# A change to a kernel

A Trainium2 kernel in Tile for eight cores. Each change is traced through the code before it is run; then its result is given, and at the end why.

## The inputs

From the reference program:

~~~python
D_MODEL = 2048
BATCH = 1
SEQ = 256
DEPTH = 2
GRID_W = 64
CTX_LEN = 256
N_EVEN = (DEPTH + 1) // 2
N_ODD = DEPTH // 2
HG_HEADS = 8
HG_DK = 128
HG_DV = 128
HG_WIDTH = HG_HEADS * HG_DK
SG_GROUPS = 8
SG_CH = 128
SG_WIDTH = SG_GROUPS * SG_CH
SG_CHUNK = 128
FT_GROUPS = 4
IN_SIZES = (HG_WIDTH, HG_WIDTH, HG_WIDTH, HG_WIDTH, HG_WIDTH, SG_WIDTH, SG_WIDTH)
IN_WIDTH = sum(IN_SIZES)
IN_SPLITS = tuple(int(s) for s in np.cumsum(IN_SIZES)[:-1])
HG_STATE_COLS = 3 * HG_WIDTH
MIX_WIDTH = HG_WIDTH + SG_WIDTH
D_FF = 4 * D_MODEL
N_MOD = 6
EPS = 1e-6
kernel_name = "hybrid_hgrn2_gmlp_fnet_flow_block"
_first_inputs = setup_float32
_narrow_inputs = setup_float32
~~~

The reference program's inputs, by name, type and shape, before any split over the cores:

~~~text
x: bfloat16 [1, 256, 2048]
c: bfloat16 [1, 2048]
ctx: bfloat16 [1, 256, 2048]
c_ctx: bfloat16 [2048]
w_ada: bfloat16 [2, 2048, 12288]
b_ada: bfloat16 [2, 12288]
norm_gain: bfloat16 [2, 4, 2048]
w_in: bfloat16 [1, 2048, 7168]
w_out: bfloat16 [1, 2048, 2048]
lb_raw: bfloat16 [2, 3, 1024]
hg_norm_gain: bfloat16 [1, 1024]
sg_w: bfloat16 [1, 8, 128, 128]
sg_b: bfloat16 [1, 8, 128]
sg_ln_gain: bfloat16 [1, 1024]
sg_ln_bias: bfloat16 [1, 1024]
w_fourier: bfloat16 [1, 2048, 2048]
w_mlp_in: bfloat16 [2, 2048, 8192]
w_mlp_out: bfloat16 [2, 8192, 2048]
~~~

## The kernel

This version passes the check below. Parts that the changes do not touch are left out, as marked.

~~~python
import numpy as np
import ml_dtypes
from concourse import mybir
import concourse.bass as bass
BF = mybir.dt.bfloat16
F32 = mybir.dt.float32
ACT = mybir.ActivationFunctionType
ALU = mybir.AluOpType
AX = mybir.AxisListType
GROUPS = [list(range(8))]
D = 2048
KT = 16
EPS = 1e-6
HALVES = 2
TC = 16
GELU_C = 1.5957691216057308
# ... lines 17 to 23 left out
def _tables():
    r = np.arange(128)[:, None]
    t = np.arange(128)[None, :]
    mt = np.zeros((128, 2, 9, 128), np.float32)
    mask = np.zeros((128, 2, 8, 128), np.float32)
# ... lines 29 to 33 left out
    for l in range(7):
# ... lines 35 to 39 left out
        same = (s // (2 * L)) == (t // (2 * L))
# ... lines 41 to 43 left out
        mask[:, 1, l] = same & sr & (~tr)
    mask[:, 0, 7] = s == t
    mask[:, 1, 7] = s == t
    dd = np.arange(512)[:, None]
    ff = np.arange(512)[None, :]
    ang = 2 * np.pi * ((dd * ff) % 512) / 512
    cd = np.zeros((4, 128, 2, 2, 256), np.float64)
    cos = (np.cos(ang) / np.sqrt(512)).reshape(4, 128, 2, 256)
    sin = (np.sin(ang) / np.sqrt(512)).reshape(4, 128, 2, 256)
    cd[:, :, :, 0] = cos
    cd[:, :, :, 1] = sin
    cd = cd.transpose(1, 2, 0, 3, 4)
    a = np.arange(256)
    ang2 = 2 * np.pi * ((a[:, None] * a[None, :]) % 256) / 256
# ... lines 58 to 64 stand in the diff
    def __call__(self, out, in_, parts=2):
        step = out.shape[1] // parts
        for i in range(parts):
            sl = slice(i * step, i * step + step)
            self.one(out[:, sl], in_[:, sl])
    def one(self, out, in_):
        inst = self.eng.dma_start(out=out, in_=in_).ins
        if len(self.done) >= self.depth:
            self.tc.add_manual_dep(
                inst, self.done[-self.depth].name,
                mybir.DependencyInfo(mybir.DependencyClass.Sync, mybir.DependencyReason.DATA),
                reason="bounded bulk loads",
            )
        self.done.append(inst)
def kernel(tc, ins, outs):
    nc = tc.nc
    V, S, PE, SP, PL = nc.vector, nc.scalar, nc.tensor, nc.sync, nc.gpsimd
    out = outs[0]
    mt_np, mask_np, cd_np, cl_np, id_np = _tables()
    mt_d = nc.inline_tensor(mt_np, "mt_tab")
# ... lines 85 to 89 left out
    cp = tc.sbuf_pool(name="const", bufs=1)
    wp = tc.sbuf_pool(name="weights", bufs=1)
    sp_ = tc.sbuf_pool(name="work", bufs=1)
    pp = tc.psum_pool(name="ps", bufs=1)
    with cp as cpool, wp as wpool, sp_ as work, pp as psum:
        def ct(shape, dt, name):
            return cpool.tile(shape, dt, name=name, tag=name)
        def wt(shape, dt, name, tag=None, bufs=1):
            return work.tile(shape, dt, name=name, tag=tag or name, bufs=bufs)
        def bank(name, dt=F32):
            return psum.tile([128, 512 if dt == F32 else 1024], dt, name=name, tag="bank", bufs=7)
# ... lines 101 to 107 stand in the diff
        S.dma_start(out=crow[0:16, :], in_=ins["c"][0, :].rearrange("(k p) -> k p", p=128))
        S.dma_start(out=crow[16:32, :], in_=ins["c_ctx"][:].rearrange("(k p) -> k p", p=128))
        ident = ct([128, 128], BF, "ident")
        S.dma_start(out=ident[:], in_=id_d[:, :])
        pid_a = nc.scalar.partition_id()
        lbrow = ct([6, 128], BF, "lbrow")
        S.dma_start(out=lbrow[:], in_=ins["lb_raw"][:, :, bass.ds(pid_a * 128, 128)].rearrange("d l c -> (d l) c"))
        grow = ct([128, 128], BF, "grow")
        S.dma_start(out=grow[:], in_=ins["norm_gain"][:, :, :].rearrange("l i (k p) -> (l i k) p", p=128))
        brow = ct([96, 2, 128], BF, "brow")
        S.dma_start(out=brow[:], in_=ins["b_ada"][:, :].rearrange("l (k p) -> k l p", p=128))
        wada = ins["w_ada"]
        ada = {}
        def load_ada(l, j):
            src = wada[l].rearrange("(k p) n -> p k n", p=128)
            ada[l, j] = [ring([128, 8, 256], f"ada{l}_{j}_{g}") for g in range(2)]
            for g in range(2):
                bulk(ada[l, j][g][:], src[:, 8 * g:8 * g + 8, bass.ds(pid_s * 256 + j * D, 256)])
        toks = {"x": [], "ctx": []}
# ... lines 127 to 136 left out
        load_toks("ctx", 1)
        vrow = ct([3, 128], BF, "vrow")
        PL.dma_start(out=vrow[0:1, :], in_=ins["hg_norm_gain"][0:1, bass.ds(pid_p * 128, 128)])
        PL.dma_start(out=vrow[1:2, :], in_=ins["sg_ln_gain"][0:1, bass.ds(pid_p * 128, 128)])
        PL.dma_start(out=vrow[2:3, :], in_=ins["sg_ln_bias"][0:1, bass.ds(pid_p * 128, 128)])
        sgb = ct([128, 128], BF, "sgb")
        PL.dma_start(out=sgb[:], in_=ins["sg_b"][0][bass.ds(pid_p, 1), :].broadcast_to([128, 128]))
        sgw = ct([128, 128], BF, "sgw")
        PL.dma_start(out=sgw[:], in_=ins["sg_w"][0][bass.ds(pid_p, 1), :, :].rearrange("g t s -> (g t) s"))
        xown = wt([HALVES * TC, D], BF, "xown", tag="s4", bufs=6)
        for hf in range(HALVES):
            PL.dma_start(out=xown[hf * TC:hf * TC + TC, :], in_=ins["x"][0][bass.ds(pid_p * TC + 128 * hf, TC), :])
        win_src = ins["w_in"][0].rearrange("(k p) (q c) -> p k q c", p=128, q=7)
        win = {}
# ... lines 151 to 162 stand in the diff
        load_win(5)
        load_win(4)
        wo = [ring([128, D], f"wo{k}") for k in range(2)]
        for k in range(2):
            bulk(wo[k][:], ins["w_out"][0][bass.ds(pid_s * 128 + 1024 * k, 128), :])
        for j in (2, 3, 4):
            load_ada(0, j)
        def load_w1(l):
            t = [ring([128, 2, 1024], f"w1_{l}_{c}") for c in range(8)]
            src = ins["w_mlp_in"][l].rearrange("(k p) n -> p k n", p=128)
            for c in range(8):
                bulk(t[c][:], src[:, 2 * c:2 * c + 2, :])
            return t
        def load_w2(l):
            t = [ring([128, D], f"w2_{l}_{c}") for c in range(8)]
            for c in range(8):
                bulk(t[c][:], ins["w_mlp_out"][l, c * 128:c * 128 + 128, :])
            return t
        w1 = {0: load_w1(0)}
        load_ada(0, 5)
        w2 = {0: load_w2(0)}
        for j in (0, 1, 2):
            load_ada(1, j)
        cd = ring([128, 4, 512], "cd")
# ... lines 187 to 199 stand in the diff
        V.memset(onesH[:], 1.0 / 128)
        ones1 = ct([128, 128], BF, "ones1")
        V.memset(ones1[:], 1.0)
        onesF = ct([128, 128], F32, "onesF")
        V.memset(onesF[:], 1.0)
        epst = ct([128, 1], F32, "epst")
        V.memset(epst[:], EPS)
        def rsqrt(dst, src, scale=1.0):
            S.activation(dst, src, ACT.Sqrt, bias=epst[:, 0:1], scale=scale)
            V.reciprocal(dst, dst)
        lanes = iter(range(100))
        def exchange(dst, src, pattern, kind):
            with tc.collective(replica_groups=GROUPS, shared_outs=[dst], sems=1, stream=f"x{next(lanes)}") as cc:
                n = cc.remote_dma_broadcast_einops(dst, src, remote_sem=cc.sems[0], **{kind: pattern})
                cc.wait_inc(cc.sems[0], n, acquire=[dst])
        def gemv(l, js, nv):
            p = small(f"ps_ada{l}_{js[0]}")
            nm = len(js)
            pv = p[:, 0:nm * 2 * nv].rearrange("p (j n v) -> p j n v", j=nm, n=2)
            for ji, j in enumerate(js):
                for n in range(2):
                    for k in range(KT):
                        PE.matmul(pv[:, ji, n, :], lhsT=ada[l, j][k // 8][:, k % 8, n * 128:n * 128 + 128], rhs=cs[:, k, 0:nv], start=(k == 0), stop=(k == KT - 1))
            mine = ct([128, nm, 2, nv], F32, f"mine{l}_{js[0]}")
            V.tensor_copy(mine[:].rearrange("p j n v -> p (j n v)"), p[:, 0:nm * 2 * nv])
            allm = ct([128, 8, nm, 2, nv], F32, f"allm{l}_{js[0]}")
            exchange(allm[:].rearrange("p r j n v -> p r (j n v)"), mine[:].rearrange("p j n v -> p (j n v)"), "R p f -> S p R f", "repeat")
            def finish():
                full = ct([128, nv, nm, KT], F32, f"mod{l}_{js[0]}")
                for v in range(nv):
                    for ji, j in enumerate(js):
                        V.tensor_tensor(full[:, v, ji, :].rearrange("p (r n) -> p r n", r=8), allm[:, :, ji, :, v], bada[:, l, j, :].rearrange("p (r n) -> p r n", r=8), ALU.add)
                return full
# ... lines 233 to 239 stand in the diff
        PE.transpose(psb[:, 32:38], lbrow[:], ident[0:6, 0:6])
        sqj = wt([128, D], BF, "sqj", tag="s4", bufs=6)
        sqv = wt([128, D], BF, "sqv", tag="s4", bufs=6)
        st = {}
        diag = {}
        for nm in ("x", "ctx"):
            st[nm] = ct([128, 2], F32, f"st_{nm}")
            diag[nm] = ct([128, 2, 128], BF, f"diag_{nm}")
        def stat(nm, a):
            if a == 0:
                S.activation(sqj[:], toks[nm][0][:], ACT.Square, accum_out=st[nm][:, 0:1])
            else:
                V.scalar_tensor_tensor(sqv[:], toks[nm][1][:], 1.0, toks[nm][1][:], ALU.mult, ALU.mult, accum_out=st[nm][:, 1:2])
        def mk_diag(nm):
            rsqrt(st[nm][:], st[nm][:], 1.0 / D)
            for a in range(2):
                V.tensor_scalar(diag[nm][:, a, :], ident[:], st[nm][:, a:a + 1], None, ALU.mult)
# ... lines 257 to 271 left out
        for d_ in range(2):
# ... lines 273 to 276 left out
        lb = ct([128, 2, 128], F32, "lb")
        om = ct([128, 2, 128], F32, "om")
        V.tensor_copy(lb[:].rearrange("p d c -> p (d c)"), psl[:, 0:256])
        V.tensor_scalar(om[:].rearrange("p d c -> p (d c)"), psl[:, 0:256], -1.0, 1.0, ALU.mult, ALU.add)
        PE.transpose(psb[:, 128:256], grow[:], ident[:])
        PE.transpose(psb[:, 256:352], brow[:, 0, :], ident[0:96, 0:96])
        PE.transpose(psb[:, 384:480], brow[:, 1, :], ident[0:96, 0:96])
        gain = ct([128, 2, 4, KT], F32, "gain")
        V.tensor_copy(gain[:].rearrange("p l i k -> p (l i k)"), psb[:, 128:256])
        bada = ct([128, 2, 6, KT], F32, "bada")
        V.tensor_copy(bada[:, 0].rearrange("p i k -> p (i k)"), psb[:, 256:352])
        V.tensor_copy(bada[:, 1].rearrange("p i k -> p (i k)"), psb[:, 384:480])
        fin01 = gemv(0, (0, 1), 2)
        stat("x", 1)
        mk_diag("x")
        stat("ctx", 0)
        m01 = fin01()
# ... lines 294 to 355 stand in the diff
        S.activation(th[:, 0, :], zQG[:, 0:256], ACT.Tanh, scale=0.5)
        S.mul(qg[:, 0, :], zQG[:, 0:256], 0.5 * 128.0 ** -0.5)
        V.scalar_tensor_tensor(qT[:], th[:, 0, :], 1.0, qg[:, 0, :], ALU.add, ALU.mult)
        pk = bank("ps_k", BF)
        for d_ in range(2):
            for a in range(2):
# ... lines 362 to 378 stand in the diff
                    S.activation(E[:, d_, c0:c0 + 4, a * 128:a * 128 + 128], p[:].rearrange("p (l t) -> p l t", l=4), ACT.Exp)
                if c0:
                    edge = 127 if d_ == 0 else 128
                    V.tensor_copy(esc[:, d_:d_ + 1], E[:, d_, 7, edge:edge + 1])
# ... lines 383 to 389 stand in the diff
        S.activation(ests[:].rearrange("p d t -> p (d t)"), p[:, 0:256], ACT.Exp)
        for d_ in range(2):
# ... lines 392 to 414 stand in the diff
                i = 0
                for st_, slot in seq:
                    for part in (lhi, llo):
                        PE.matmul(pwv[:, a, d_, :], lhsT=st_, rhs=part[:, slot, d_, :], start=(i == 0), stop=(i == n - 1))
# ... lines 419 to 455 stand in the diff
                    p = bank("ps_sc")
                    for l in range(4):
                        lv = 4 * hb + l
                        if lv < 7:
                            lh, rh = KP[:, d_, lv, ts], QP[:, d_, lv, ts]
                        else:
# ... lines 462 to 479 stand in the diff
        lvar = wt([128, 2], F32, "lvar")
        V.tensor_tensor(lvar[:], lsum[:, 0, :], lsum[:, 0, :], ALU.mult)
        V.tensor_tensor(lvar[:], lsum[:, 1, :], lvar[:], ALU.subtract)
        V.tensor_scalar(lvar[:], lvar[:], 0.0, None, ALU.max)
        rsqrt(lvar[:], lvar[:])
# ... lines 485 to 505 stand in the diff
            t = ct([128, KT], F32, f"{nm}{l}")
            V.tensor_tensor(t[:], ap, gain[:, l, gi, :], ALU.mult)
            return t
        def ffn_mods(l, shift, scale):
            Af[l] = ct([128, KT], F32, f"Af{l}")
            pre_scale(Af[l][:], l, 2, scale)
# ... lines 512 to 550 stand in the diff
            snd = wt([128, 8, KT, TC], BF, f"snd{nm}{hf}", tag="s4", bufs=6)
            for n4 in range(4):
                p = bank(f"ps_p{nm}")
                for n in range(4):
                    nt = 4 * n4 + n
                    for k in range(nk):
                        PE.matmul(p[:, n * 128:n * 128 + 128], lhsT=lhs_of(k, nt), rhs=rhs_of(k), start=(k == 0), stop=(k == nk - 1))
                src = p[:].rearrange("p (n s t) -> p n s t", n=4, s=8)
                dst = snd[:, :, 4 * n4:4 * n4 + 4, :].rearrange("p s n t -> p n s t")
                if n4 % 2:
                    S.copy(dst, src)
                else:
                    V.tensor_copy(dst, src)
# ... lines 564 to 581 left out
        def chain(hf, rcv, GP, nm, pre=None, send=None):
            ps_ = bank(f"ps_s{nm}")
            for r in range(8):
                PE.matmul(ps_[:, 0:KT * TC], lhsT=ident[:], rhs=rcv[hf][:, r, :], start=(r == 0), stop=(r == 7))
            mix = ps_[:, 0:KT * TC].rearrange("p (k t) -> p k t", k=KT)
            y = wt([128, KT, TC], F32, f"y{nm}{hf}", tag="y", bufs=2)
            V.tensor_tensor(y[:], mix, bt(GP()), ALU.mult)
            r = yield from rms(mix, f"a{nm}{hf}")
            V.tensor_tensor(y[:], y[:], bk(r[:]), ALU.mult)
            if pre is None:
                xb = wt([128, KT, TC], BF, f"xb{hf}", tag="h", bufs=2)
                V.tensor_tensor(xb[:], xres[hf][:], y[:], ALU.add)
                yield
                yield from send(hf, xb)
                return
            V.tensor_tensor(xres[hf][:], xres[hf][:], y[:], ALU.add)
            A, B = pre()
            z = wt([128, KT, TC], F32, f"z{nm}{hf}", tag="y", bufs=2)
            V.tensor_tensor(z[:], xres[hf][:], bt(A), ALU.mult)
            r = yield from rms(xres[hf][:], f"b{nm}{hf}")
            V.tensor_tensor(z[:], z[:], bk(r[:]), ALU.mult)
            h = wt([128, KT, TC], BF, f"h{nm}{hf}", tag="h", bufs=2)
            V.tensor_tensor(h[:], z[:], bt(B), ALU.add)
            send(hf, h)
        def gather_to(dst, nm):
            def send(hf, h):
                ag = wt([128, 8, KT, TC], BF, f"ag{nm}{hf}", tag="t9", bufs=3)
                exchange(ag[:].rearrange("p r k t -> p r (k t)"), h[:].rearrange("p k t -> p (k t)"), "R p f -> S p R f", "repeat")
                dst[hf] = ag
            return send
        def up(l, hf, ag, act):
            act[hf] = wt([128, 8, 128], BF, f"act{l}{hf}", tag="s2", bufs=8)
            for f4 in range(2):
                p = bank(f"ps_u{l}")
                for f in range(4):
                    ft = 4 * f4 + f
                    for k in range(KT):
                        PE.matmul(p[:, f * 128:f * 128 + 128].rearrange("p (r t) -> p r t", r=8), lhsT=w1[l][k // 2][:, k % 2, ft * 128:ft * 128 + 128], rhs=ag[hf][:, :, k, :], start=(k == 0), stop=(k == KT - 1))
                    if f == 3:
                        S.activation(act[hf][:, 4 * f4:4 * f4 + 4, :].rearrange("p f t -> p (f t)"), p[:], ACT.Relu)
                        a_ = act[hf][:, 4 * f4:4 * f4 + 4, :].rearrange("p f t -> p (f t)")
                        V.tensor_tensor(a_, a_, p[:], ALU.mult)
                    yield
        def down(l, hf, act, out):
            return partial(hf, 8, lambda k, nt: w2[l][k][:, nt * 128:nt * 128 + 128], lambda k: act[hf][:, k, :], f"m{l}", out)
        def run(*gens):
            gens = list(gens)
            while gens:
                for g in list(gens):
                    if next(g, gens) is gens:
                        gens.remove(g)
# ... lines 633 to 643 stand in the diff
            run(down(l, 0, act, rcv))
            u1 = up(l, 1, ag, act)
            c0 = None
            steps(u1, 4)
            if between:
                between()
            steps(u1, 1)
            c0 = chain(0, rcv, GP, f"m{l}", pre, send)
            steps(c0, 1)
            steps(u1, 1)
            steps(c0, 1)
            run(u1)
            d1 = down(l, 1, act, rcv)
            steps(d1, 1)
            run(c0)
            run(d1)
            if after:
                after()
            run(chain(1, rcv, GP, f"m{l}", pre, send))
# ... lines 663 to 669 stand in the diff
            f02 = gemv(1, (0, 1, 2), 1)
            m5 = f5()
            GPf[0] = post_gain(0, 3, m5[:, 0, 0, :], "GPf")
            m02 = f02()
            m1["A"] = ct([128, KT], F32, "A1")
            pre_scale(m1["A"][:], 1, 0, m02[:, 0, 1, :])
            m1["B"] = m02[:, 0, 0, :]
            GPm[1] = post_gain(1, 1, m02[:, 0, 2, :], "GPm")
        def mods1b():
            m35 = gemv(1, (3, 4, 5), 1)()
            GPf[1] = post_gain(1, 3, m35[:, 0, 2, :], "GPf")
            ffn_mods(1, m35[:, 0, 0, :], m35[:, 0, 1, :])
        fgat = {}
        def send_fourier(hf, h):
            hs = wt([128, 4, 2, 4, TC], BF, f"hs{hf}", tag="hs", bufs=2)
            for j in range(2):
                V.tensor_copy(hs[:, :, j], h[:].rearrange("p (g k) t -> p g k t", g=4))
            fgat[hf] = wt([128, 8, 4, TC], BF, f"fg{hf}", tag="fgat", bufs=2)
            exchange(fgat[hf][:].rearrange("p r k t -> p r (k t)"), hs[:].rearrange("p g j k t -> p (g j) (k t)"), "R p S f -> S p R f", "rearrange")
        tcs = wt([128, 2, 512], BF, "tcs")
        def chan_dft(hf):
            gk = wt([128, 4, 8, TC], BF, f"gk{hf}", tag="gk", bufs=2)
            V.tensor_copy(gk[:].rearrange("p k r t -> p r k t"), fgat[hf][:])
            p = bank("ps_f1")
# ... lines 694 to 700 stand in the diff
        for f in range(2):
            p = bank("ps_f2")
            i = 0
            for a in range(2):
                for c in range(2):
                    PE.matmul(p[:, 0:256], lhsT=tcs[:, a, c * 256 + f * 128:c * 256 + f * 128 + 128], rhs=cl[:, a, c, :], start=(i == 0), stop=(i == 3))
                    i += 1
            if f:
                S.copy(yT[:, f, :], p[:, 0:256])
            else:
                V.tensor_copy(yT[:, f, :], p[:, 0:256])
# ... lines 712 to 718 stand in the diff
                p = bank("ps_fin", BF)
                for k in range(8):
                    PE.transpose(p[0:TC, k * 128:k * 128 + 128], xb[:, 8 * k8 + k, :], ident[:])
                if k8:
                    S.copy(xo[:, 1024:2048], p[0:TC, :])
                else:
                    V.tensor_copy(xo[:, 0:1024], p[0:TC, :])
            fin = wt([128, D], BF, f"fin{hf}", tag="s4", bufs=6)
            exchange(fin[:], xo[:], "R p c -> S (R p) c", "repeat")
            SP.dma_start(out=out[0, 128 * hf:128 * hf + 128, :], in_=fin[:])
            yield
        mlp_block(1, agg, lambda: GPf[1][:], None, send_out, None, None)
        late.__exit__(None, None, None)
~~~

## The check

Each version is built for the chip and then run in the instruction-level simulator with its race detector on. The run must end, and the outputs must be finite and agree with the reference within bounds. A version can fail by a data race, a semaphore race, a deadlock, NaN or inf, wrong values, a read of memory that it has not written, or a refusal by the build. The simulator fills memory that was never written with NaN and refuses most reads of bytes that still belong to an earlier tile. Tile gives a tile its slot at its first write; tiles of one tag take their slots in the order in which the code first writes them, while other ready work may be reordered; a deadlock over slots is found when the kernel is built.

## Change 1, to the kernel above

~~~diff
--- before.py
+++ after.py
@@ -58,7 +58,7 @@
     cl = np.stack([np.cos(ang2) / 16.0, -np.sin(ang2) / 16.0], axis=1)
     cl = cl.reshape(2, 128, 2, 256).transpose(1, 0, 2, 3)
     bf = ml_dtypes.bfloat16
-    return [np.ascontiguousarray(v).astype(bf) for v in (mt.reshape(128, -1), mask.reshape(128, -1), cd.reshape(128, -1), cl.reshape(128, -1), np.eye(128, dtype=np.float32))]
+    return [np.ascontiguousarray(v).astype(bf) for v in (np.concatenate([mt[:, :, 0:8].reshape(128, -1), mt[:, :, 8].reshape(128, -1)], axis=1), mask.reshape(128, -1), cd.reshape(128, -1), cl.reshape(128, -1), np.eye(128, dtype=np.float32))]
 class _Pieces:
     def __init__(self, tc, eng, depth):
         self.tc, self.eng, self.depth, self.done = tc, eng, depth, []
@@ -101,7 +101,7 @@
         def small(name):
             return psum.tile([128, 512], F32, name=name, tag="small", bufs=1)
         bulk = _Pieces(tc, SP, 4)
-        NRING = 23
+        NRING = 25
         def ring(shape, name):
             return wpool.tile(shape, BF, name=name, tag="ring", bufs=NRING)
         crow = ct([32, 128], BF, "crow")
@@ -151,12 +151,14 @@
         def load_win(q):
             win[q] = ring([128, KT, 128], f"win{q}")
             bulk(win[q][:], win_src[:, :, q, bass.ds(pid_s * 128, 128)])
-        mt = ct([128, 2, 9, 128], BF, "mt")
-        mask = ct([128, 2, 8, 128], BF, "mask")
+        mt = ring([128, 2, 8, 128], "mt")
+        mts = ct([128, 2, 128], BF, "mts")
+        mask = ring([128, 2, 8, 128], "mask")
         load_win(0)
         load_win(1)
         load_win(3)
-        bulk(mt[:].rearrange("p a b c -> p (a b c)"), mt_d[:, :])
+        bulk(mt[:].rearrange("p a b c -> p (a b c)"), mt_d[:, 0:2048])
+        bulk(mts[:].rearrange("p a c -> p (a c)"), mt_d[:, 2048:2304], 1)
         load_win(2)
         load_win(6)
         bulk(mask[:].rearrange("p a b c -> p (a b c)"), mask_d[:, :])
@@ -187,13 +189,6 @@
         cl = ct([128, 2, 2, 256], BF, "cl")
         bulk(cd[:].rearrange("p a b -> p (a b)"), cd_d[:, bass.ds((pid_s % 2) * 2048, 2048)])
         bulk(cl[:].rearrange("p a b c -> p (a b c)"), cl_d[:, :])
-        wf = [ring([128, D], f"wf{k}") for k in range(2)]
-        for k in range(2):
-            bulk(wf[k][:], ins["w_fourier"][0, k * 128:k * 128 + 128, :])
-        for j in (3, 4, 5):
-            load_ada(1, j)
-        w1[1] = load_w1(1)
-        w2[1] = load_w2(1)
         onesD = ct([128, 128], BF, "onesD")
         V.memset(onesD[:], 1.0 / D)
         onesH = ct([128, 1], BF, "onesH")
@@ -233,7 +228,7 @@
             return finish
         def pre_scale(dst, l, gi, scale_ap):
             V.scalar_tensor_tensor(dst, scale_ap, 1.0, gain[:, l, gi, :], ALU.add, ALU.mult)
-        first = tc.manual_schedule(engines={mybir.EngineType.Activation, mybir.EngineType.DVE})
+        first = tc.manual_schedule(engines={mybir.EngineType.Activation, mybir.EngineType.DVE, mybir.EngineType.PE})
         first.__enter__()
         psb = psum.tile([128, 1024], BF, name="ps_cb", tag="bank", bufs=7)
         PE.transpose(psb[:, 0:32], crow[:], ident[0:32, 0:32])
@@ -294,62 +289,71 @@
         A0 = ct([128, 2, KT], F32, "A0")
         for v in range(2):
             pre_scale(A0[:, v, :], 0, 0, m01[:, v, 1, :])
-        hT = {}
-        for v, nm in ((0, "x"), (1, "ctx")):
-            hT[nm] = wt([128, KT, 256], BF, f"hT_{nm}", tag="t9", bufs=3)
-            for k2 in range(KT // 2):
-                if v == 0 and k2 == 4:
-                    stat("ctx", 1)
-                if v == 0 and k2 == 7:
-                    mk_diag("ctx")
-                p = bank(f"ps_t{nm}")
-                for k in range(2):
-                    for a in range(2):
-                        kk_ = 2 * k2 + k
-                        PE.matmul(p[:, k * 256 + a * 128:k * 256 + a * 128 + 128], lhsT=toks[nm][a][:, kk_ * 128:kk_ * 128 + 128], rhs=diag[nm][:, a, :], start=True, stop=True)
-                k = 2 * k2
-                S.activation(hT[nm][:, k, :], p[:, 0:256], ACT.Identity, bias=m01[:, v, 0, k:k + 1], scale=A0[:, v, k:k + 1])
-                k = k + 1
-                V.tensor_scalar(hT[nm][:, k, :], p[:, 256:512], A0[:, v, k:k + 1], m01[:, v, 0, k:k + 1], ALU.mult, ALU.add)
+        hT = {nm: wt([128, KT, 256], BF, f"hT_{nm}", tag="t9", bufs=3) for nm in ("x", "ctx")}
         xT, cT = hT["x"], hT["ctx"]
-        first.__exit__(None, None, None)
-        early = tc.manual_schedule(engines={mybir.EngineType.Activation})
-        early.__enter__()
+        def turn(nm, k2):
+            v = 0 if nm == "x" else 1
+            p = bank(f"ps_t{nm}")
+            for k in range(2):
+                for a in range(2):
+                    kk_ = 2 * k2 + k
+                    PE.matmul(p[:, k * 256 + a * 128:k * 256 + a * 128 + 128], lhsT=toks[nm][a][:, kk_ * 128:kk_ * 128 + 128], rhs=diag[nm][:, a, :], start=True, stop=True)
+            k = 2 * k2
+            S.activation(hT[nm][:, k, :], p[:, 0:256], ACT.Identity, bias=m01[:, v, 0, k:k + 1], scale=A0[:, v, k:k + 1])
+            k = k + 1
+            V.tensor_scalar(hT[nm][:, k, :], p[:, 256:512], A0[:, v, k:k + 1], m01[:, v, 0, k:k + 1], ALU.mult, ALU.add)
         def z_tok(dst, src, q, a):
             for k in range(KT):
                 PE.matmul(dst, lhsT=src[:, k, a * 128:a * 128 + 128], rhs=win[q][:, k, :], start=(k == 0), stop=(k == KT - 1))
         def z_chan(dst, q):
             for k in range(KT):
                 PE.matmul(dst, lhsT=win[q][:, k, :], rhs=xT[:, k, :], start=(k == 0), stop=(k == KT - 1))
+        def z_f(nm, d_, a):
+            z_tok(zF[nm][:, (2 * a + d_) * 128:(2 * a + d_) * 128 + 128], hT[nm], d_, a)
+        for k2 in range(KT // 2):
+            if k2 == 4:
+                stat("ctx", 1)
+            if k2 == 7:
+                mk_diag("ctx")
+            turn("x", k2)
         zF = {}
-        for nm, src in (("x", xT), ("c", cT)):
-            zF[nm] = bank(f"zF{nm}")
-            for d_ in range(2):
-                for a in range(2):
-                    z_tok(zF[nm][:, (2 * a + d_) * 128:(2 * a + d_) * 128 + 128], src, d_, a)
-        zQG = bank("zQG")
-        z_chan(zQG[:, 0:256], 3)
-        zI = bank("zI")
-        for i, (src, a) in enumerate(((xT, 0), (xT, 1), (cT, 0), (cT, 1))):
-            z_tok(zI[:, i * 128:i * 128 + 128], src, 2, a)
+        zF["x"] = bank("zFx")
+        i = 0
+        for d_ in range(2):
+            for a in range(2):
+                z_f("x", d_, a)
+                turn("ctx", i)
+                turn("ctx", i + 1)
+                i += 2
         lhi = wt([128, 4, 2, 128], BF, "lhi", tag="s2", bufs=8)
         llo = wt([128, 4, 2, 128], BF, "llo", tag="s2", bufs=8)
         kk = wt([128, 4, 2, 128], BF, "kk", tag="s2", bufs=8)
         vv = wt([128, 4, 128], BF, "vv")
         fgs = {}
-        for nm in ("x", "c"):
+        def gate(nm, pair):
             fgs[nm] = wt([128, 2, 2, 128], F32, f"fg{nm}", tag="s2", bufs=8)
-            S.activation(fgs[nm][:].rearrange("p a d k -> p (a d k)"), zF[nm][:], ACT.Sigmoid)
-        for nm, pair in (("x", 0), ("c", 1)):
+            fs = fgs[nm][:]
+            S.activation(fs.rearrange("p a d k -> p (a d k)"), zF[nm][:], ACT.Sigmoid)
+            V.tensor_tensor(fs, fs, om[:].unsqueeze(1).broadcast_to([128, 2, 2, 128]), ALU.mult)
+            V.tensor_tensor(fs, fs, lb[:].unsqueeze(1).broadcast_to([128, 2, 2, 128]), ALU.add)
+            V.tensor_scalar(kk[:, 2 * pair:2 * pair + 2], fs, -1.0, 1.0, ALU.mult, ALU.add)
+        def logs(nm, pair):
             sl = slice(2 * pair, 2 * pair + 2)
             fs = fgs[nm][:]
-            V.tensor_tensor(fs, fs, om[:].unsqueeze(1).broadcast_to([128, 2, 2, 128]), ALU.mult)
-            V.tensor_tensor(fs, fs, lb[:].unsqueeze(1).broadcast_to([128, 2, 2, 128]), ALU.add)
-            V.tensor_scalar(kk[:, sl], fs, -1.0, 1.0, ALU.mult, ALU.add)
             S.activation(fs, fs, ACT.Ln)
             V.tensor_copy(lhi[:, sl], fs)
             V.tensor_tensor(llo[:, sl], fs, lhi[:, sl], ALU.subtract)
-        V.tensor_copy(vv[:].rearrange("p i c -> p (i c)"), zI[:])
+        gate("x", 0)
+        zF["c"] = bank("zFc")
+        hT["c"] = cT
+        for d_ in range(2):
+            for a in range(2):
+                z_f("c", d_, a)
+        gate("c", 1)
+        logs("x", 0)
+        logs("c", 1)
+        zQG = bank("zQG")
+        z_chan(zQG[:, 0:256], 3)
         th = wt([128, 2, 256], F32, "th", tag="s2", bufs=8)
         qg = wt([128, 2, 256], F32, "qg", tag="s2", bufs=8)
         qT = wt([128, 256], BF, "qT")
@@ -362,17 +366,22 @@
                 PE.transpose(pk[:, (2 * d_ + a) * 128:(2 * d_ + a) * 128 + 128], kk[:, a, d_, :], ident[:])
         kT = wt([128, 2, 256], BF, "kT")
         S.copy(kT[:].rearrange("p d t -> p (d t)"), pk[:, 0:512])
+        zI = bank("zI")
+        for a in range(2):
+            z_tok(zI[:, a * 128:a * 128 + 128], xT, 2, a)
         E = wt([128, 2, 8, 256], BF, "E", tag="t9", bufs=3)
         KP = wt([128, 2, 7, 256], BF, "KP", tag="t9", bufs=3)
         kst = wt([128, 2, 128], BF, "kst")
         ests = wt([128, 2, 128], BF, "ests")
         qfar = wt([128, 2, 128], BF, "qfar")
         esc = wt([128, 2], F32, "esc")
+        QP = E
         def dec(dst, a, d_, c0, cn):
+            tab = mt[:, d_, c0:c0 + cn, :] if c0 < 8 else mts[:, d_, :].unsqueeze(1)
             for i, part in enumerate((lhi, llo)):
-                PE.matmul(dst, lhsT=part[:, a, d_, :], rhs=mt[:, d_, c0:c0 + cn, :].rearrange("p l t -> p (l t)"), start=(i == 0), stop=(i == 1))
-        for d_ in range(2):
-            for c0 in (0, 4):
+                PE.matmul(dst, lhsT=part[:, a, d_, :], rhs=tab.rearrange("p l t -> p (l t)"), start=(i == 0), stop=(i == 1))
+        for c0 in (0, 4):
+            for d_ in range(2):
                 for a in range(2):
                     p = bank("ps_dec")
                     dec(p[:], a, d_, c0, 4)
@@ -383,7 +392,6 @@
                 n = 4 if c0 == 0 else 3
                 V.tensor_tensor(KP[:, d_, c0:c0 + n], E[:, d_, c0:c0 + n, :], kT[:, d_, :].unsqueeze(1).broadcast_to([128, n, 256]), ALU.mult)
                 V.tensor_tensor(E[:, d_, c0:c0 + 4, :], E[:, d_, c0:c0 + 4, :], qT[:].unsqueeze(1).broadcast_to([128, 4, 256]), ALU.mult)
-        QP = E
         p = bank("ps_dec")
         for d_ in range(2):
             dec(p[:, d_ * 128:d_ * 128 + 128], d_, d_, 8, 1)
@@ -392,23 +400,12 @@
             V.tensor_tensor(kst[:, d_, :], ests[:, d_, :], kT[:, d_, d_ * 128:d_ * 128 + 128], ALU.mult)
         V.tensor_scalar(qfar[:, 0, :], QP[:, 0, 7, 128:256], esc[:, 0:1], None, ALU.mult)
         V.tensor_scalar(qfar[:, 1, :], QP[:, 1, 7, 0:128], esc[:, 1:2], None, ALU.mult)
-        pt = bank("ps_sg", BF)
-        PE.transpose(pt[:, 0:128], sgw[:], ident[:])
-        PE.transpose(pt[:, 128:131], vrow[:], ident[0:3, 0:3])
-        sgT = wt([128, 128], BF, "sgT")
-        V.tensor_copy(sgT[:], pt[:, 0:128])
-        vcol = ct([128, 3], F32, "vcol")
-        V.tensor_copy(vcol[:], pt[:, 128:131])
-        pm = bank("ps_mix")
-        PE.matmul(pm[:, 256:384], lhsT=ones1[:], rhs=sgT[:], start=True, stop=True)
-        rb = wt([128, 128], F32, "rb")
-        V.scalar_tensor_tensor(rb[:], pm[:, 256:384], vcol[:, 2:3], sgb[:], ALU.mult, ALU.add)
         pw = bank("ps_cw")
         pwv = pw[:].rearrange("p (a d k) -> p a d k", a=2, d=2)
         for a in range(2):
             for d_ in range(2):
                 far = (d_ == 0 and a == 0) or (d_ == 1 and a == 1)
-                seq = [(mt[:, d_, 8, :], 2 + a)]
+                seq = [(mts[:, d_, :], 2 + a)]
                 if far:
                     seq.append((ones1[:], 3 - a))
                 n = 2 * len(seq)
@@ -419,37 +416,8 @@
                         i += 1
         wdec = wt([128, 2, 2, 128], BF, "wdec")
         S.activation(wdec[:].rearrange("p a d k -> p (a d k)"), pw[:], ACT.Exp)
-        V.tensor_tensor(wdec[:], wdec[:], kk[:, 2:4], ALU.mult)
-        pst = bank("ps_st")
-        for d_ in range(2):
-            for a in range(2):
-                PE.matmul(pst[:, d_ * 128:d_ * 128 + 128], lhsT=wdec[:, a, d_, :], rhs=vv[:, 2 + a, :], start=(a == 0), stop=(a == 1))
-        state = wt([128, 2, 128], BF, "state")
-        V.tensor_copy(state[:].rearrange("p d v -> p (d v)"), pst[:, 0:256])
-        zVU = bank("zVU")
-        for a in range(2):
-            z_tok(zVU[:, a * 128:a * 128 + 128], xT, 6, a)
-        gz = wt([128, 2, 256], F32, "gz", tag="s2", bufs=8)
-        ge = wt([128, 2, 256], F32, "ge", tag="s2", bufs=8)
-        def gelu(i):
-            z = zVU[:, i * 256:i * 256 + 256]
-            g_, e_ = gz[:, i, :], ge[:, i, :]
-            S.activation(e_, z, ACT.Square)
-            S.mul(g_, z, 0.5)
-            V.tensor_scalar(e_, e_, 0.044715, 1.0, ALU.mult, ALU.add)
-            V.tensor_tensor(e_, e_, g_, ALU.mult)
-            S.activation(e_, e_, ACT.Tanh, scale=GELU_C)
-            V.scalar_tensor_tensor(g_, e_, 1.0, g_, ALU.add, ALU.mult)
-        gelu(0)
-        lst = wt([128, 2, 2], F32, "lst")
-        gsq = wt([128, 256], F32, "gsq")
-        V.tensor_reduce(lst[:, 0, :], gz[:, 0, :].rearrange("p (a c) -> p a c", a=2), AX.X, ALU.add)
-        V.tensor_tensor(gsq[:], gz[:, 0, :], gz[:, 0, :], ALU.mult)
-        V.tensor_reduce(lst[:, 1, :], gsq[:].rearrange("p (a c) -> p a c", a=2), AX.X, ALU.add)
-        lall = wt([128, 8, 4], F32, "lall")
-        exchange(lall[:], lst[:].rearrange("p a b -> p (a b)"), "R p f -> S p R f", "repeat")
         sm = wt([128, 2, 2, 8, 128], BF, "sm", tag="t9", bufs=3)
-        for hb in range(2):
+        def scores(hb):
             for d_ in range(2):
                 for a in range(2):
                     ts = slice(a * 128, a * 128 + 128)
@@ -462,18 +430,76 @@
                             lh, rh = kT[:, d_, ts], qT[:, ts]
                         PE.matmul(p[:, l * 128:l * 128 + 128], lhsT=lh, rhs=rh, start=True, stop=True)
                     V.tensor_tensor(sm[:, d_, a, 4 * hb:4 * hb + 4, :], p[:].rearrange("p (l t) -> p l t", l=4), mask[:, d_, 4 * hb:4 * hb + 4, :], ALU.mult)
+        zVU = bank("zVU")
+        gz = wt([128, 2, 256], F32, "gz", tag="s2", bufs=8)
+        ge = wt([128, 2, 256], F32, "ge", tag="s2", bufs=8)
+        def gelu_in(i):
+            z = zVU[:, i * 256:i * 256 + 256]
+            g_, e_ = gz[:, i, :], ge[:, i, :]
+            S.activation(e_, z, ACT.Square)
+            S.mul(g_, z, 0.5)
+            V.tensor_scalar(e_, e_, 0.044715, 1.0, ALU.mult, ALU.add)
+            V.tensor_tensor(e_, e_, g_, ALU.mult)
+            S.activation(e_, e_, ACT.Tanh, scale=GELU_C)
+        def gelu_out(i):
+            g_, e_ = gz[:, i, :], ge[:, i, :]
+            V.scalar_tensor_tensor(g_, e_, 1.0, g_, ALU.add, ALU.mult)
+        for a in range(2):
+            z_tok(zVU[:, a * 128:a * 128 + 128], xT, 6, a)
+        V.tensor_tensor(wdec[:], wdec[:], kk[:, 2:4], ALU.mult)
+        gelu_in(0)
+        scores(0)
+        for a in range(2):
+            z_tok(zI[:, 256 + a * 128:256 + a * 128 + 128], cT, 2, a)
+        gelu_out(0)
+        lst = wt([128, 2, 2], F32, "lst")
+        gsq = wt([128, 256], F32, "gsq")
+        V.tensor_reduce(lst[:, 0, :], gz[:, 0, :].rearrange("p (a c) -> p a c", a=2), AX.X, ALU.add)
+        V.tensor_tensor(gsq[:], gz[:, 0, :], gz[:, 0, :], ALU.mult)
+        V.tensor_reduce(lst[:, 1, :], gsq[:].rearrange("p (a c) -> p a c", a=2), AX.X, ALU.add)
+        lall = wt([128, 8, 4], F32, "lall")
+        exchange(lall[:], lst[:].rearrange("p a b -> p (a b)"), "R p f -> S p R f", "repeat")
+        S.copy(vv[:].rearrange("p i c -> p (i c)"), zI[:])
+        scores(1)
         px = bank("ps_x")
         PE.matmul(px[:, 0:128], lhsT=kst[:, 0, :], rhs=QP[:, 0, 7, 128:256], start=True, stop=True)
         PE.matmul(px[:, 128:256], lhsT=kst[:, 1, :], rhs=QP[:, 1, 7, 0:128], start=True, stop=True)
         xsc = wt([128, 2, 128], BF, "xsc")
         S.copy(xsc[:].rearrange("p d t -> p (d t)"), px[:, 0:256])
         z_chan(zVU[:, 256:512], 5)
-        gelu(1)
+        gelu_in(1)
+        pst = bank("ps_st")
+        for d_ in range(2):
+            for a in range(2):
+                PE.matmul(pst[:, d_ * 128:d_ * 128 + 128], lhsT=wdec[:, a, d_, :], rhs=vv[:, 2 + a, :], start=(a == 0), stop=(a == 1))
+        state = wt([128, 2, 128], BF, "state")
+        S.copy(state[:].rearrange("p d v -> p (d v)"), pst[:, 0:256])
+        gelu_out(1)
         z_chan(zQG[:, 256:512], 4)
         gT = wt([128, 256], F32, "gT")
         S.activation(th[:, 1, :], zQG[:, 256:512], ACT.Tanh, scale=0.5)
         S.mul(qg[:, 1, :], zQG[:, 256:512], 0.5)
+        pt = bank("ps_sg", BF)
+        PE.transpose(pt[:, 0:128], sgw[:], ident[:])
+        PE.transpose(pt[:, 128:131], vrow[:], ident[0:3, 0:3])
+        sgT = wt([128, 128], BF, "sgT")
+        V.tensor_copy(sgT[:], pt[:, 0:128])
+        vcol = ct([128, 3], F32, "vcol")
+        V.tensor_copy(vcol[:], pt[:, 128:131])
         V.scalar_tensor_tensor(gT[:], th[:, 1, :], 1.0, qg[:, 1, :], ALU.add, ALU.mult)
+        xres = []
+        p = bank("ps_xo", BF)
+        for k in range(KT):
+            PE.transpose(p[:, k * 32:k * 32 + 32], xown[:, k * 128:k * 128 + 128], ident[0:32, 0:32])
+        for hf in range(HALVES):
+            xr = ct([128, KT, TC], F32, f"xres{hf}")
+            V.tensor_copy(xr[:], p[:, 0:512].rearrange("p (k h t) -> p h k t", h=2, t=TC)[:, hf])
+            xres.append(xr)
+        fin24 = gemv(0, (2, 3, 4), 1)
+        pm = bank("ps_mix")
+        PE.matmul(pm[:, 256:384], lhsT=ones1[:], rhs=sgT[:], start=True, stop=True)
+        rb = wt([128, 128], F32, "rb")
+        V.scalar_tensor_tensor(rb[:], pm[:, 256:384], vcol[:, 2:3], sgb[:], ALU.mult, ALU.add)
         lsum = wt([128, 2, 2], F32, "lsum")
         V.tensor_reduce(lsum[:].rearrange("p a b -> p (a b)"), lall[:].rearrange("p r f -> p f r"), AX.X, ALU.add)
         V.tensor_scalar(lsum[:], lsum[:], 1.0 / 1024, None, ALU.mult)
@@ -485,21 +511,45 @@
         vln = wt([128, 2, 128], BF, "vln")
         for a in range(2):
             V.tensor_scalar(vln[:, a, :], gz[:, 0, a * 128:a * 128 + 128], lsum[:, 0, a:a + 1], lvar[:, a:a + 1], ALU.subtract, ALU.mult)
+        po = bank("ps_o")
+        for a in range(2):
+            ts = slice(a * 128, a * 128 + 128)
+            terms = []
+            for hb in range(2):
+                for d_ in range(2):
+                    for lv in range(4 * hb, 4 * hb + 4):
+                        terms.append((vv[:, a, :], sm[:, d_, a, lv, :]))
+            if a == 0:
+                terms.append((vv[:, 1, :], xsc[:, 1, :]))
+                terms.append((state[:, 0, :], QP[:, 0, 7, ts]))
+                terms.append((state[:, 1, :], qfar[:, 1, :]))
+            else:
+                terms.append((vv[:, 0, :], xsc[:, 0, :]))
+                terms.append((state[:, 1, :], QP[:, 1, 7, ts]))
+                terms.append((state[:, 0, :], qfar[:, 0, :]))
+            for i, (lh, rh) in enumerate(terms):
+                PE.matmul(po[:, ts], lhsT=lh, rhs=rh, start=(i == 0), stop=(i == len(terms) - 1))
+        osq = wt([128, 256], BF, "osq")
+        S.activation(osq[:], po[:, 0:256], ACT.Square)
         for a in range(2):
             PE.matmul(pm[:, a * 128:a * 128 + 128], lhsT=vln[:, a, :], rhs=sgT[:], start=True, stop=True)
+        pn = small("ps_on")
+        for a in range(2):
+            PE.matmul(pn[:, a:a + 1], lhsT=osq[:, a * 128:a * 128 + 128], rhs=onesH[:], start=True, stop=True)
+        V.scalar_tensor_tensor(gT[:], gT[:], vcol[:, 0:1], po[:, 0:256], ALU.mult, ALU.mult)
+        orstd = wt([128, 2], F32, "orstd")
+        rsqrt(orstd[:], pn[:, 0:2])
+        odg = wt([128, 2, 128], BF, "odg")
+        for a in range(2):
+            V.tensor_scalar(odg[:, a, :], ident[:], orstd[:, a:a + 1], None, ALU.mult)
+        pb = bank("ps_ob")
+        PE.matmul(pb[:, 0:256], lhsT=ones1[:], rhs=odg[:].rearrange("p a t -> p (a t)"), start=True, stop=True)
+        om2 = wt([128, 2, 256], BF, "om2")
         mixT = wt([128, 2, 128], F32, "mixT")
         V.scalar_tensor_tensor(mixT[:], pm[:, 0:256].rearrange("p (a t) -> p a t", a=2), vcol[:, 1:2], rb[:].unsqueeze(1).broadcast_to([128, 2, 128]), ALU.mult, ALU.add)
-        om2 = wt([128, 2, 256], BF, "om2")
         V.tensor_tensor(om2[:, 1, :], mixT[:].rearrange("p a t -> p (a t)"), gz[:, 1, :], ALU.mult)
-        fin24 = gemv(0, (2, 3, 4), 1)
-        xres = []
-        p = bank("ps_xo", BF)
-        for k in range(KT):
-            PE.transpose(p[:, k * 32:k * 32 + 32], xown[:, k * 128:k * 128 + 128], ident[0:32, 0:32])
-        for hf in range(HALVES):
-            xr = ct([128, KT, TC], F32, f"xres{hf}")
-            V.tensor_copy(xr[:], p[:, 0:512].rearrange("p (k h t) -> p h k t", h=2, t=TC)[:, hf])
-            xres.append(xr)
+        V.tensor_tensor(om2[:, 0, :], gT[:], pb[:, 0:256], ALU.mult)
+        first.__exit__(None, None, None)
         m24 = fin24()
         GPm, GPf, Af, Bf = {}, {}, {}, {}
         def post_gain(l, gi, ap, nm):
@@ -512,39 +562,14 @@
             Bf[l] = shift
         GPm[0] = post_gain(0, 1, m24[:, 0, 0, :], "GPm")
         ffn_mods(0, m24[:, 0, 1, :], m24[:, 0, 2, :])
-        po = bank("ps_o")
-        for a in range(2):
-            ts = slice(a * 128, a * 128 + 128)
-            terms = []
-            if a == 0:
-                terms.append((state[:, 0, :], QP[:, 0, 7, ts]))
-                terms.append((state[:, 1, :], qfar[:, 1, :]))
-                terms.append((vv[:, 1, :], xsc[:, 1, :]))
-            else:
-                terms.append((state[:, 1, :], QP[:, 1, 7, ts]))
-                terms.append((state[:, 0, :], qfar[:, 0, :]))
-                terms.append((vv[:, 0, :], xsc[:, 0, :]))
-            for hb in range(2):
-                for d_ in range(2):
-                    for lv in range(4 * hb, 4 * hb + 4):
-                        terms.append((vv[:, a, :], sm[:, d_, a, lv, :]))
-            for i, (lh, rh) in enumerate(terms):
-                PE.matmul(po[:, ts], lhsT=lh, rhs=rh, start=(i == 0), stop=(i == len(terms) - 1))
-        osq = wt([128, 256], BF, "osq")
-        S.activation(osq[:], po[:, 0:256], ACT.Square)
-        pn = small("ps_on")
-        for a in range(2):
-            PE.matmul(pn[:, a:a + 1], lhsT=osq[:, a * 128:a * 128 + 128], rhs=onesH[:], start=True, stop=True)
-        orstd = wt([128, 2], F32, "orstd")
-        rsqrt(orstd[:], pn[:, 0:2])
-        odg = wt([128, 2, 128], BF, "odg")
-        for a in range(2):
-            V.tensor_scalar(odg[:, a, :], ident[:], orstd[:, a:a + 1], None, ALU.mult)
-        pb = bank("ps_ob")
-        PE.matmul(pb[:, 0:256], lhsT=ones1[:], rhs=odg[:].rearrange("p a t -> p (a t)"), start=True, stop=True)
-        V.scalar_tensor_tensor(gT[:], gT[:], vcol[:, 0:1], po[:, 0:256], ALU.mult, ALU.mult)
-        V.tensor_tensor(om2[:, 0, :], gT[:], pb[:, 0:256], ALU.mult)
-        early.__exit__(None, None, None)
+        wft = wt([128, 2, D], BF, "wf", tag="t9", bufs=3)
+        wf = [wft[:, k, :] for k in range(2)]
+        for k in range(2):
+            bulk(wf[k], ins["w_fourier"][0, k * 128:k * 128 + 128, :])
+        for j in (3, 4, 5):
+            load_ada(1, j)
+        w1[1] = load_w1(1)
+        w2[1] = load_w2(1)
         late = tc.manual_schedule(engines={mybir.EngineType.PE})
         late.__enter__()
         def partial(hf, nk, lhs_of, rhs_of, nm, out):
@@ -633,11 +658,11 @@
         def steps(g, n):
             for _ in range(n):
                 next(g, None)
-        def later(fn):
-            def gen():
-                fn()
-                yield
-            return gen()
+        def two_chains(c0, c1):
+            steps(c0, 2)
+            steps(c1, 1)
+            run(c0)
+            run(c1)
         def mlp_block(l, ag, GP, pre, send, between, after):
             act, rcv = {}, {}
             run(up(l, 0, ag, act))
@@ -663,7 +688,7 @@
         rcvo, agf = {}, {}
         for hf in range(HALVES):
             run(partial(hf, 2, lambda k, nt: wo[k][:, nt * 128:nt * 128 + 128], lambda k: om2[:, k, hf * 128:hf * 128 + 128], "o", rcvo))
-        run(*[chain(hf, rcvo, lambda: GPm[0][:], "o", lambda: (Af[0][:], Bf[0]), gather_to(agf, "o")) for hf in range(HALVES)])
+        two_chains(*[chain(hf, rcvo, lambda: GPm[0][:], "o", lambda: (Af[0][:], Bf[0]), gather_to(agf, "o")) for hf in range(HALVES)])
         m1 = {}
         def mods1():
             f5 = gemv(0, (5,), 1)
@@ -694,7 +719,8 @@
             for k in range(4):
                 PE.matmul(p[:], lhsT=gk[:, k].rearrange("p r t -> p (r t)"), rhs=cd[:, k, :], start=(k == 0), stop=(k == 3))
             S.copy(tcs[:, hf, :], p[:])
-        mlp_block(0, agf, lambda: GPf[0][:], lambda: (m1["A"][:], m1["B"]), send_fourier, mods1, mods1b)
+        mods1()
+        mlp_block(0, agf, lambda: GPf[0][:], lambda: (m1["A"][:], m1["B"]), send_fourier, mods1b, None)
         chan_dft(0)
         chan_dft(1)
         yT = wt([128, 2, 256], BF, "yT")
@@ -712,7 +738,7 @@
         rcvf, agg = {}, {}
         for hf in range(HALVES):
             run(partial(hf, 2, lambda k, nt: wf[k][:, nt * 128:nt * 128 + 128], lambda k: yT[:, k, hf * 128:hf * 128 + 128], "f", rcvf))
-        run(*[chain(hf, rcvf, lambda: GPm[1][:], "f", lambda: (Af[1][:], Bf[1]), gather_to(agg, "f")) for hf in range(HALVES)])
+        two_chains(*[chain(hf, rcvf, lambda: GPm[1][:], "f", lambda: (Af[1][:], Bf[1]), gather_to(agg, "f")) for hf in range(HALVES)])
         def send_out(hf, xb):
             xo = wt([TC, D], BF, f"xo{hf}", tag="s4", bufs=6)
             for k8 in range(2):
~~~

### Trace

1. The diff, hunk by hunk.
- `_tables`: the `mt` table is re-laid as levels 0..7 (2048 columns), then level 8 (256 columns).
- `NRING` goes from 23 to 25; `mt` and `mask` become tiles of tag `ring`; `mts` is a new const tile with its own load.
- The loads of `wf`, ada(1,3..5), w1[1] and w2[1] leave this place.
- `first` now covers Activation, DVE and PE.
- `turn`, `z_f`, `gate` and `logs` replace the straight loops; both `hT` tiles (tag `t9`) stay. `zI` is split: x half early, context half late.
- `dec` uses `mts` for level 8, and the loops over `c0` and `d_` swap.
- `scores`, `gelu_in` and `gelu_out` are split and moved; so are state, sg, xres, gemv(0,(2,3,4)) and the output sums. `first.__exit__` moves to after `om2`; `early` disappears.
- `wf` becomes one `t9` tile, loaded after that exit.
- `two_chains` replaces a `run`; `mods1` and `mods1b` are called earlier.

2. Table layout. Does `mt_d[:, 0:2048]` match `[128,2,8,128]`? `mt[:, :, 0:8]` flattens to 2·8·128 = 2048 columns with direction outermost, as the tile has it. Level 8 gives 2·128 = 256, columns 2048:2304, in `mts[:, d_, :]`. `dec(..., 8, 1)` takes `mts[:, d_, :].unsqueeze(1)`, [128,1,128], flattened to 128. The `pw` sum reads `mts[:, d_, :]` too. `bulk(..., 1)` gives one part with step 256. The layout agrees.

3. Space. A ring tile is 16·128·2 = 4096 bytes per partition; `mt` and `mask` are 2·8·128·2 = 4096 each. Two more ring slots add 8192 and `mts` adds 512; the old const `mt` (4608) and `mask` (4096) remove 8704. The net is zero. `wf` is 2·2048·2 = 8192, the size of a `hT` tile. No growth.

4. Names. `turn("ctx", i)` indexes `hT["ctx"]`, `m01[:, 1]` and `diag["ctx"]`. `mk_diag("ctx")` runs at k2 = 7 of the x loop, before `turn("ctx", 0)`. The interleave covers i = 0, 2, 4, 6, each with its successor, so all 8 pairs are written before `z_f("c", ...)`; `hT["c"] = cT` is set just before that. `kk[:, 2*pair:2*pair+2]` is written in `gate` before `logs` overwrites `fs` in place. These close.

5. Operand columns of `zF`: (2a+d_)·128 gives 0, 256, 128, 384 in loop order (d,a) = (0,0),(0,1),(1,0),(1,1), each a complete start..stop group. Groups do not overlap in time, so a later start bit clears only bits, not finished data. For `zI`, the x half finishes at columns 0:256 and the context half later starts afresh at 256:512. That holds for the same reason: the Trainium skill's PSUM page says the first matmul of a group clears written bits, not data.

6. Now tag `t9` with `bufs=3`. First writes in code order: `hT_x` (turn x), `hT_ctx` (turn ctx), `E` (Exp after the first `ps_dec`), `KP` (first multiply after E), `sm` (scores). The first three fill the three slots. The question is which is released for `KP`.
- `hT_x`: its readers are z_tok for `zF`, z_chan 3, z_tok for `zI`, then `z_tok(zVU..., xT, 6, a)`, `z_chan(zVU[:, 256:512], 5)` and `z_chan(zQG[:, 256:512], 4)`. The last three stand after the `KP` writes.
- `hT_ctx`: after `z_f("c", ...)`, there remains `z_tok(zI[:, 256 + a * 128:...], cT, 2, a)`. That stands after `scores(0)`.
- `E`: it is `QP`, read through the `po` sum.

So at the first `V.tensor_tensor(KP[:, d_, c0:c0 + n], ...)` with d_=0, c0=0, no slot is free, and the write must wait for the context half of `zI` on PE or something later.

7. Can that PE work run ahead? Before the change PE was not among `first`'s engines; `zI` with all four (src, a) pairs was written before E, and remaining PE work could move forward. Now `first` lists `EngineType.PE` and stays open until after `om2`. Its body is not shown; the name and the engine list say that those engines keep the code's order. PE order is then: decs, level 8, `pw`, zVU from win 6, `scores(0)`, then the context half of `zI`.

8. The first trip of `scores(0)`: hb=0, d_=0, a=0, l=0 gives lv=0 < 7, so `lh, rh = KP[:, d_, lv, ts], QP[:, d_, lv, ts]`. The matmul reads `KP`, hence waits for the `KP` write on DVE. That write waits for `hT_ctx`'s slot. The slot is released by the `zI` matmuls that stand behind this same matmul on PE. The cycle is: KP multiply → release of hT_ctx → z_tok(zI, cT) → scores(0) → KP multiply. `hT_x` offers no way out: its last reader, z_chan 4, stands later still on PE. `E` offers none, as its readers `px` and `po` also follow.

9. A second check of the same kind: even with a slot for `KP`, `sm` is the fifth tile. Its first write is `V.tensor_tensor(sm[:, ...], p[:]...)` inside `scores(0)`. `E` and `KP` are live through scores(1), so it needs both `hT` tiles' slots recycled in turn; after `KP` takes one, only `hT_x` is left, released after z_chan 4. `scores(0)` has four (d_, a) trips, four banks, which PE might fill ahead; but `scores(1)`'s four follow with `zVU`, `zQG`, `zI` and others holding banks (7 in all), and DVE's `gelu_out(0)` sits behind `sm` in DVE order. PE reaches z_chan 4 only after all eight score banks, while at most 7−3 = 4 are free. So this cycle closes as well.

10. Remaining places. In ring, 25 tiles precede w1_0 (4 toks, 4 ada, 9 win/mt/mask, 2 wo, 6 ada) and `cd` is the 50th; 50−25 = 25, all releasable before the first gather, so the `wf` load chained after `cd` does not wait on w1_0. `two_chains` steps generators that `run` accepts. `mods1` uses ada(0,5) and ada(1,0..2), loaded by then. `later` has no remaining shown use. These raise nothing further.

11. Weighing. Layout, names and space hold. The slots of `t9` do not: with PE, DVE and Activation all held to code order, the fourth tile `KP` waits for matmuls that stand behind a matmul reading `KP`. This would be met while the kernel is built, before any value is computed. The one doubt is whether the manual schedule is strict, since its body is not printed. The forecast is a deadlock over slots.

Verdict before the run: it deadlocks (chance of passing: 9 in 100).

### Result

The version deadlocked.

~~~text
concourse.bass_interp.DeadlockException: Deadlock detected!
Tile KP_758 (needed by I-771, InstTensorTensor from kernel.py::393) is waiting for a slot of tag 't9' of pool 'work' (bufs=3); all of that tag's slots are held by E_757, hT_ctx_426, hT_x_425.
Tile w2_0_3_240 (needed by I-251, InstDMACopy from kernel.py::71) is waiting for a slot of tag 'ring' of pool 'weights' (bufs=25); all of that tag's slots are held by ada0_2_0_189, ada0_2_1_190, ada0_3_0_195, ada0_3_1_196, ada0_4_0_201, ada0_4_1_202, ada0_5_0_231, ada0_5_1_232, mask_156, w1_0_0_207, w1_0_1_208, w1_0_2_209, w1_0_3_210, w1_0_4_211, w1_0_5_212, w1_0_6_213, w1_0_7_214, w2_0_0_237, w2_0_1_238, w2_0_2_239, win2_169, win4_180, win5_177, wo0_183, wo1_184.
If the tiles on a line above must be live at the same time, raise bufs= for their tag or give some of them another tag.
Core 0, ins I-253, InstDMACopy from kernel.py::71 deadlocked waiting for instruction I-251, InstDMACopy from kernel.py::71 to start in instruction I-253
Core 0, ins I-254, InstDMACopy from kernel.py::71 deadlocked waiting for instruction I-251, InstDMACopy from kernel.py::71 to start in instruction I-254
Core 0, ins I-258, InstDMACopy from kernel.py::71 deadlocked waiting for instruction I-255, InstDMACopy from kernels/tile_own_8be73a5f
~~~

## Trying a fix

Steps 6 to 8 found it: KP_758 (I-771) is the fourth t9 tile, while E_757, hT_ctx_426 and hT_x_425 hold bufs=3; step 9 covers sm. Ring's w2_0_3_240 only follows. NRING must stay 25, so halves of KP and sm go to s4.

~~~diff
--- before.py
+++ after.py
@@ -371,5 +371,5 @@
             z_tok(zI[:, a * 128:a * 128 + 128], xT, 2, a)
         E = wt([128, 2, 8, 256], BF, "E", tag="t9", bufs=3)
-        KP = wt([128, 2, 7, 256], BF, "KP", tag="t9", bufs=3)
+        KP = [wt([128, 2, 4, 256], BF, f"KP{hb}", tag="s4", bufs=6) for hb in range(2)]
         kst = wt([128, 2, 128], BF, "kst")
         ests = wt([128, 2, 128], BF, "ests")
@@ -391,5 +391,5 @@
                     V.tensor_copy(esc[:, d_:d_ + 1], E[:, d_, 7, edge:edge + 1])
                 n = 4 if c0 == 0 else 3
-                V.tensor_tensor(KP[:, d_, c0:c0 + n], E[:, d_, c0:c0 + n, :], kT[:, d_, :].unsqueeze(1).broadcast_to([128, n, 256]), ALU.mult)
+                V.tensor_tensor(KP[c0 // 4][:, d_, 0:n, :], E[:, d_, c0:c0 + n, :], kT[:, d_, :].unsqueeze(1).broadcast_to([128, n, 256]), ALU.mult)
                 V.tensor_tensor(E[:, d_, c0:c0 + 4, :], E[:, d_, c0:c0 + 4, :], qT[:].unsqueeze(1).broadcast_to([128, 4, 256]), ALU.mult)
         p = bank("ps_dec")
@@ -417,5 +417,5 @@
         wdec = wt([128, 2, 2, 128], BF, "wdec")
         S.activation(wdec[:].rearrange("p a d k -> p (a d k)"), pw[:], ACT.Exp)
-        sm = wt([128, 2, 2, 8, 128], BF, "sm", tag="t9", bufs=3)
+        sm = [wt([128, 2, 2, 4, 128], BF, f"sm{hb}", tag="s4", bufs=6) for hb in range(2)]
         def scores(hb):
             for d_ in range(2):
@@ -426,9 +426,9 @@
                         lv = 4 * hb + l
                         if lv < 7:
-                            lh, rh = KP[:, d_, lv, ts], QP[:, d_, lv, ts]
+                            lh, rh = KP[hb][:, d_, l, ts], QP[:, d_, lv, ts]
                         else:
                             lh, rh = kT[:, d_, ts], qT[:, ts]
                         PE.matmul(p[:, l * 128:l * 128 + 128], lhsT=lh, rhs=rh, start=True, stop=True)
-                    V.tensor_tensor(sm[:, d_, a, 4 * hb:4 * hb + 4, :], p[:].rearrange("p (l t) -> p l t", l=4), mask[:, d_, 4 * hb:4 * hb + 4, :], ALU.mult)
+                    V.tensor_tensor(sm[hb][:, d_, a, :, :], p[:].rearrange("p (l t) -> p l t", l=4), mask[:, d_, 4 * hb:4 * hb + 4, :], ALU.mult)
         zVU = bank("zVU")
         gz = wt([128, 2, 256], F32, "gz", tag="s2", bufs=8)
@@ -519,5 +519,5 @@
                 for d_ in range(2):
                     for lv in range(4 * hb, 4 * hb + 4):
-                        terms.append((vv[:, a, :], sm[:, d_, a, lv, :]))
+                        terms.append((vv[:, a, :], sm[hb][:, d_, a, lv - 4 * hb, :]))
             if a == 0:
                 terms.append((vv[:, 1, :], xsc[:, 1, :]))
~~~

Each half is 4096 bytes, the size of an s4 slot, so space does not grow. With xown at most five s4 tiles are live, if no left-out line adds two. In t9 only hT_x, hT_ctx and E precede wf. Seven banks just cover zQG, zI, zVU and four ps_sc, which now drain. The risk is a fault hidden later, in the wf load behind cd or in the moved mods1b, whose ring counts close narrowly. Chance of passing: 77 in 100.

The patched version passed the check.

The run confirms that both slot waits are gone; the patched version was not run on a chip. The patch cures the fault and keeps the late context half of `zI`, but ties `KP` and `sm` to `s4`, whose other users stand partly in left-out lines, so "at most five" was partly a guess. "NRING must stay 25" was reasoned, not tested. Nor did a run leave out the `sm` hunks: with only `KP` out of `t9`, `sm` might take `hT_ctx`'s slot.

## Why change 1 failed

The check's statement decides the case: a tile gets its slot at its first write, and tiles of one tag are first written in code order. So, once a tag's slots are full, an engine held to code order must pass its last access, read or write, to some earlier tile that still holds a slot before it waits, directly or through another engine or slot, for the new one. In the kernel before the change all four `zI` parts stood before `E`, and `first` did not hold PE, so later PE work could move forward.

On a chip. The build stops while the instructions are being ordered, so no program exists and nothing reaches a chip.

The trace in hindsight. The forecast was right. Step 8 decided it, on the slot list of step 6. Step 9 has a false count: "at most 7−3 = 4 are free". `S.copy(vv[:].rearrange("p i c -> p (i c)"), zI[:])` needs no `sm`, so once `KP` has `hT_ctx`'s slot, zI's bank can be freed before `scores(1)`; zVU and zQG remain, leaving 7−2 = 5. Eight score banks still exceed five, so the second cycle stands (not run); the patched version lacks it, with `KP` and `sm` in `s4`. Steps 7 and 11 rested on the unprinted body of `manual_schedule`; the deadlock supports strict PE order.

To carry over. When a manual schedule is widened to another engine or instructions in it are moved, list each tag's tiles in first-write order. Check that the last accesses, reads and writes, of some earlier tile that still holds a slot stand, on each engine held to code order, before the first instruction that waits for the new tile, directly or through another engine or another tile's slot, as the score banks waited for `sm` in step 9.
